# A change to a kernel

A Trainium2 kernel in raw Bass. Each change is traced through the code before it is run; then its result is given, and at the end why.

## The inputs

From the reference program:

~~~python
D_MODEL = 1024
BATCH = 1
SEQ = 512
DEPTH = 1
DEC_BATCH = 1
DEC_SEQ = 32
PAST_LEN = 256
CHUNK = 64
EPS = 1e-6
MLA_HEADS = 8
Q_LORA = 256
KV_LORA = 128
NOPE_DIM = 64
ROPE_DIM = 32
V_DIM = 64
ROPE_THETA = 10000.0
QBLK = 128
GLA_HEADS = 4
GLA_DK = 128
GLA_DV = 256
GATE_RANK = 16
GATE_TEMP = 16.0
GLA_BLOCK = 16
N_GROUPS = 4
EXPERTS_PER_GROUP = 8
N_EXPERTS = 32
TOP_K = 2
EXPERT_FF = 512
ROUTE_BLOCK = 128
IN_SPLITS = (Q_LORA, KV_LORA, ROPE_DIM, GLA_HEADS * GLA_DK, GLA_HEADS * GLA_DK, GLA_HEADS * GLA_DV, GATE_RANK, GLA_HEADS * GLA_DV, D_MODEL, D_MODEL)
IN_COLS = Q_LORA + KV_LORA + ROPE_DIM + 2 * GLA_HEADS * GLA_DK + 2 * GLA_HEADS * GLA_DV + GATE_RANK + 2 * D_MODEL
kernel_name = "streaming_mla_gla_hier_moe"
~~~

The reference program's inputs, by name, type and shape:

~~~text
x_prompt: float32 [1, 512, 1024]
x_sample: float32 [1, 32, 1024]
cache_ckv: float32 [1, 1, 256, 128]
cache_krope: float32 [1, 1, 256, 32]
state_gla: float32 [1, 1, 4, 128, 256]
w_in: float32 [1, 1024, 5552]
g_norm_mix: float32 [1, 1024]
g_qnorm: float32 [1, 256]
w_uq: float32 [1, 256, 768]
g_kvnorm: float32 [1, 128]
w_ukv: float32 [1, 128, 1024]
w_gate2: float32 [1, 16, 512]
b_gate2: float32 [1, 512]
g_gla_norm: float32 [1, 256]
w_branch_a: float32 [1, 512, 1024]
w_branch_b: float32 [1, 1024, 1024]
w_out: float32 [1, 1024, 1024]
g_norm_ffn: float32 [1, 1024]
w_router_group: float32 [1, 1024, 4]
b_router_group: float32 [1, 4]
w_router_expert: float32 [1, 1024, 32]
b_router_expert: float32 [1, 32]
w_exp_gate: float32 [1, 32, 1024, 512]
w_exp_up: float32 [1, 32, 1024, 512]
w_exp_down: float32 [1, 32, 512, 1024]
g_norm_final: float32 [1024]
~~~

## The kernel

This version passes the check below. Parts that the changes do not touch are left out, as marked.

~~~python
from contextlib import ExitStack
import numpy as np
import concourse.bass as bass
from concourse import mybir
ALU = mybir.AluOpType
ACT = mybir.ActivationFunctionType
AX = mybir.AxisListType
F32 = mybir.dt.float32
F32R = mybir.dt.float32r
BF16 = mybir.dt.bfloat16
U32 = mybir.dt.uint32
I32 = mybir.dt.int32
P = 128
D = 1024
SEQ, DEC, PAST = 512, 32, 256
TOK = SEQ + DEC
HALF = TOK // 2
NT = 5
ROWS = [P, P, P, P, DEC]
KD = D // P
EPS = 1e-6
HEADS, Q_LORA, KV_LORA, NOPE, ROPE, VD = 8, 256, 128, 64, 32, 64
QK = NOPE + ROPE
# ... lines 24 to 26 left out
GROUPS, PER_GROUP, NE, FF = 4, 8, 32, 512
SLOTS = 64
NMAIN = NE * SLOTS
NOVER = (2 * TOK) // (SLOTS + 1)
NBLK = NE + NOVER
PAIRS = NE // 2
NSETS = 3
ROUNDS = PAIRS // NSETS
assert ROUNDS * NSETS + 1 == PAIRS
SPARE = (NE - 3) % NSETS
# ... lines 37 to 42 stand in the diff
                  ("lr", RANK), ("gr", GH * DV), ("ga", D), ("gb", D)):
    COLS[_name] = _c
    _c += _n
# ... lines 46 to 53 stand in the diff
def shape_constants():
    c = np.zeros((P, NCONST), np.float32)
    def put(name, a):
        at, n = CONST_AT[name]
        c[:, at:at + n] = a
# ... lines 59 to 63 left out
    half = ROPE // 2
    inv = np.float32(10000.0) ** (-np.arange(half, dtype=np.float32) / np.float32(half))
    pos = np.concatenate([np.arange(SEQ), PAST + np.arange(DEC)]).astype(np.float32)
    ang = (pos[None, :] * inv[:, None].astype(np.float32)).astype(np.float32)
    rope = np.zeros((P, TOK), np.float32)
    rope[64:80] = rope[80:96] = np.cos(ang)
# ... lines 70 to 88 stand in the diff
def cum_bank(c):
    return 0 if c else 2 + EARLY_CUM % 2
ATT_FILL = [("gr", j) for j in range(EARLY_GR, 8)] + [("gq", j) for j in range(4)] + [("gk", j) for j in range(4)]
# ... lines 92 to 137 left out
OUT = outputs()
OUT_INDEX = {(k, j): n for n, (k, j, _) in enumerate(OUT)}
# ... lines 140 to 151 left out
class Steps:
    def __init__(self, eng, sem):
        self.eng, self.sem, self.n = eng, sem, 0
# ... lines 155 to 157 left out
    def settle(self):
        self.eng.wait_ge(self.sem, self.n)
# ... lines 160 to 184 left out
def _build(nc, t, ctx):
    def sem(name):
        return ctx.enter_context(nc.semaphore(name))
    def flat(name):
        return t[name].rearrange("a b c -> (a b) c")
    BASE = 16512
# ... lines 191 to 201 left out
    R = Region(BASE)
    X = R("x_rows", [P, NT, D])
    cst = R("cst", [P, NCONST])
    mean256 = R("mean256", [P, P])
    mean128 = R("mean128", [P, P])
    ones = R("ones", [P, P])
# ... lines 208 to 213 stand in the diff
    g_gla = R("g_gla", [P, 2])
    g_ffn = R("g_ffn", [P, KD])
    g_rows = R("g_rows", [P, KD])
    G_FIN = R.at
    g_fin = R("g_fin", [P, D])
    w_rt = R("w_rt", [P, KD, 64])
    b_rt = R("b_rt", [P, GROUPS + NE])
    W_G2 = R.at
    w_g2 = R("w_g2", [RANK + 1, GH * DK])
    st_x = R("st_x", [P, 6, NT])
    meta = R("meta", [1, NOVER + 1], I32)
    G1 = R("gather_at", [P, NBLK])
    S1 = R("scatter_at", [P, NBLK])
    gidx = R("gidx", [P, 1], U32)
    sidx = [R(f"sidx{n}", [P, 1], U32) for n in range(2)]
    gate = R("gate", [P, 2, NT])
    last_gates = R("last_gates", [P, NT, 2])
# ... lines 231 to 238 left out
    LAST = 229344
# ... lines 240 to 294 left out
    S_smp = nc.alloc_sbuf_tensor_at("S_smp", [P, GH, DV], F32, offset=LAST - 4096)
    grs = nc.alloc_sbuf_tensor_at("grs", [P, 8, TOK], F32, offset=BASE)
    G2 = Region(GS)
    lmin = G2("lmin", [P, NT, GH * DK])
# ... lines 299 to 304 stand in the diff
    MG0 = N_.at
    sg2 = nc.alloc_sbuf_tensor_at("sg2", [P, TOK], F32, offset=N_.at)
    osq = [N_(f"osq{n}", [P, 2, TOK]) for n in range(2)]
    ors = [N_(f"ors{n}", [P, TOK]) for n in range(2)]
# ... lines 309 to 315 left out
    E_ = Region(YT)
    yT = E_("yT", [P, 8, TOK])
    mg_hi = E_("mg_hi", [P, 8, TOK], F32R)
# ... lines 319 to 325 stand in the diff
    hg = K_("hg", [P, 2, FF])
    hT2 = K_("hT2", [P, 2, 4, SLOTS])
    yo = K_("yo", [P, 2, FF])
    W_ = Region(K_.at)
    parts = [W_(f"we{n}", [P, 4096]) for n in range(3 * NSETS)]
    we = [parts[1:4], parts[4:7], [parts[0], parts[7], parts[8]]]
    PART = 16384
    assert K_.at + PART >= HT and K_.at + 6 * PART <= YT and K_.at + 7 * PART <= MG and W_.at >= F_.at
    RT = W_.at
# ... lines 335 to 347 stand in the diff
    assert [parts.index(p) for p in we[SPARE]] == [0, 7, 8]
    def gate_home(n, j):
        return sg1 if n else sg0 if j < EARLY_A else sg2
    def con(name, rows=P):
        at, n = CONST_AT[name]
        return cst[0:rows, at:at + n]
    proj = ctx.enter_context(nc.psum_tensor("proj", [P, 2, 2, 512], F32))
    bank = ctx.enter_context(nc.psum_tensor("bank", [P, 4, 512], F32))
    rows = nc.dram_tensor("token_rows", (TOK, D), F32, kind="Internal").ap()
# ... lines 357 to 366 left out
    proj_read = [sem(f"proj_read{n}") for n in range(2)]
# ... lines 368 to 377 left out
    last_gates_ready = sem("last_gates_ready")
# ... lines 379 to 393 left out
    proj_done = sem("proj_done")
# ... lines 395 to 436 left out
    ob_high = sem("ob_high")
    ob_ready = sem("ob_ready")
# ... lines 439 to 450 stand in the diff
    rt_exp_in = sem("rt_exp_in")
    rt_exp_out = sem("rt_exp_out")
# ... lines 453 to 460 stand in the diff
    xsb_set = sem("xsb_set")
    dispatched = sem("dispatched")
    all_stored = sem("all_stored")
    more_idx = sem("more_idx")
    meta_ready = sem("meta_ready")
# ... lines 466 to 494 left out
    def chunk_views(L, c):
# ... lines 496 to 501 left out
        return (part(0, n0).rearrange("p (h s l) -> p h s l", h=GH, s=ns),
                part(n0, n1).rearrange("p (h s l) -> p h s l", h=GH, s=ns),
                part(n0 + n1, n1).rearrange("p (h l) -> p h l", h=GH),
                late[:, 0:n1].rearrange("p (h l) -> p h l", h=GH),
# ... lines 506 to 533 stand in the diff
        return (bank[:, 0:2, :], proj[:, 0, :, :], bank[:, 2:4, :], proj[:, 1, :, :])[i % 4]
    def x2_source(i):
        return bank[:, 0:2, :] if i in (0, 3) else proj[:, OUT_INDEX["x2", i] % 2, :, :]
    block = ctx.enter_context(nc.Block())
    @block.sync
    def _(sp):
        def weight_source(n):
            kind, j = WT[n]
            dst = raw[n % NRAW]
            if kind == "kr":
                d3 = dst[:, :].rearrange("p (k c) -> p k c", k=KD)
                src = w_in.rearrange("(k p) c -> p k c", p=P)
# ... lines 546 to 548 left out
            if kind == "uq":
                d4 = dst[:, :].rearrange("p (k h c) -> p k h c", k=2, h=4)
                src = w_uq.rearrange("(k p) (h c) -> p k h c", p=P, c=QK)
# ... lines 552 to 638 left out
        full, rest = divmod(NE - NSETS - 3, 2 * NSETS)
# ... lines 640 to 686 left out
    def _(pool):
# ... lines 688 to 698 left out
        def low_output(h):
            two = slice(2 * h, 2 * h + 2)
            pool.wait_ge(ob_high, h + 1)
            nc.gpsimd.tensor_tensor(ob_lo[:, two, :], gqk[:, two, :], ob_hi[:, two, :].bitcast(F32),
                                    ALU.subtract).then_inc(ob_ready, 1)
        def gate_output(h):
            two = slice(2 * h, 2 * h + 2)
            pool.wait_ge(osq_ready, h + 1)
            nc.gpsimd.tensor_tensor(gqk[:, two, :], gqk[:, two, :], grs[:, two, :], ALU.mult).then_inc(og_gated, 1)
# ... lines 708 to 722 left out
        def scatter(s, done):
            pool.indirect_dma_start(out=ys[:, :], out_offset=bass.IndirectOffsetOnAxis(ap=sidx[s][:, 0:1], axis=0),
# ... lines 725 to 736 stand in the diff
        pool.wait_ge(ys_zeroed, 16)
        pool.wait_ge(gidx_ready, 2)
        pool.sem_inc(dispatched, 1)
        gather(xsb, P, xs_loaded)
        def put(it, u):
            pool.wait_ge(yo_ready, it * (2 * NSETS) + u + 1)
            pool.sem_inc(dispatched, 1)
            scatter(u % 2, ys_stored[u % 2])
        def pair(it, m):
# ... lines 746 to 748 left out
            if not last_pair(it, m):
                pool.wait_ge(gidx_ready, it * NSETS + m + 3)
                pool.sem_inc(dispatched, 1)
# ... lines 752 to 754 left out
        pool.wait_ge(meta_ready, 1)
# ... lines 756 to 774 left out
    def _(pe):
        ident = con("ident")
# ... lines 777 to 837 left out
        for half in range(2):
# ... lines 839 to 843 left out
        for half in range(2):
# ... lines 845 to 942 left out
        for c in range(NT):
            L = ROWS[c]
# ... lines 945 to 951 left out
        def decays(c):
            L = ROWS[c]
# ... lines 954 to 980 left out
        for c in range(NT):
            L = ROWS[c]
# ... lines 983 to 1026 left out
            mm.then_inc(proj_done, 1)
        def o_mean(h):
# ... lines 1029 to 1034 left out
            mm.then_inc(proj_done, 1)
# ... lines 1036 to 1047 left out
        for j in range(EARLY_A, 8):
            for kind in ("ga", "wa", "gb", "wb"):
                product(kind, j)
# ... lines 1051 to 1073 stand in the diff
                out = proj[:, slot, :, :]
# ... lines 1075 to 1113 stand in the diff
        def up(s, cols, wg, wu, done, half=None):
            for k in range(KD):
                if half and k in (0, KD // 2):
# ... lines 1117 to 1127 left out
        def down(s, wd, done, half=None):
# ... lines 1129 to 1144 left out
        def pair(it, m):
# ... lines 1146 to 1148 left out
            for s in range(2):
# ... lines 1150 to 1155 left out
                    go_down(it, u - 1)
                if s:
                    turn_rows(it * (16 * NSETS) + 16 * m + 32)
# ... lines 1159 to 1164 stand in the diff
        pe.wait_ge(meta_ready, 1)
        n_more = pe.value_load(meta[0:1, NOVER:NOVER + 1], min_val=0, max_val=NOVER)
        with pe.If(n_more > 0):
# ... lines 1168 to 1192 left out
        def last_rows(s, i, start, stop):
            r = ROWS[i]
            out = pick_out(i)
            for half in range(2):
                rows_ = slice(64 * half, 64 * half + 64)
# ... lines 1198 to 1246 left out
    def _(act):
        step = Steps(act, act_seq)
# ... lines 1249 to 1254 left out
        def out_of(kind, j):
            o = OUT_INDEX[kind, j]
            act.wait_ge(proj_done, o + 1)
            w = OUT[o][2]
            if w is not None and LAST_OUT[w] == o and w + NHIGH < len(WT):
                high(w + NHIGH)
            return o, proj[:, o % 2, :, 0:HALF]
        def halves(ap):
            return ap.rearrange("p (a b) -> p a b", a=2)
# ... lines 1264 to 1287 left out
        o, ps = out_of("kv", 0)
        nc.scalar.copy(halves(kvr[:, :]), ps)
        nc.scalar.activation(halves(kvs[:, :]), ps, ACT.Square).then_inc(proj_read[o % 2], 1)
        o, ps = out_of("kr", 0)
# ... lines 1292 to 1368 left out
        for c in range(NT):
            L = ROWS[c]
# ... lines 1371 to 1373 left out
        for func, scale, bias in ((ACT.Exp, -1.0, 0.0), (ACT.Ln, 1.0, 1.0)):
# ... lines 1375 to 1378 left out
        def copy_decays(c):
            L = ROWS[c]
# ... lines 1381 to 1386 left out
        def exponentials(c):
            L = ROWS[c]
# ... lines 1389 to 1406 left out
        def gate_value(n, kind, j):
            o, ps = out_of(kind, j)
# ... lines 1409 to 1412 left out
        for c in range(NT):
            L = ROWS[c]
# ... lines 1415 to 1431 left out
            src = proj[:, o % 2, :, :].rearrange("p a (n l) -> p (a n) l", n=4)[:, :, 0:L]
# ... lines 1433 to 1437 left out
        def o_root(h):
            o, ps = out_of("om", h)
# ... lines 1440 to 1442 left out
        def o_high(h):
            act.wait_ge(og_ready, h + 1)
            nc.scalar.copy(ob_hi[:, 2 * h:2 * h + 2, :], gqk[:, 2 * h:2 * h + 2, :]).then_inc(ob_high, 1)
        ogo = OUT_INDEX["og", 4]
        act.wait_ge(proj_read[ogo % 2], ogo // 2 + 1)
# ... lines 1448 to 1465 left out
        for j in range(8):
            if j >= EARLY_A:
                gate_value(0, "ga", j)
# ... lines 1469 to 1494 stand in the diff
            nc.scalar.activation(v, v, ACT.Exp).then_inc(rt_exp_out, 1)
        def pair(it, m):
            for s in range(2):
                act.wait_ge(up_done, it * (2 * NSETS) + 2 * m + s + 1)
                nc.scalar.activation(hg[0:SLOTS, s, :], proj[0:SLOTS, s, 0, :], ACT.Silu).then_inc(silu_done, 1)
        run_pairs(act, pair)
        act.wait_ge(meta_ready, 1)
        n_more = act.value_load(meta[0:1, NOVER:NOVER + 1], min_val=0, max_val=NOVER)
        with act.If(n_more > 0):
            act.wait_ge(hT2_done, NE - 2)
            with act.Fori(0, NOVER) as b:
                with act.If(b < n_more):
                    act.wait_ge(more_up, b + 1)
                    nc.scalar.activation(hg[0:SLOTS, 0, :], proj[0:SLOTS, 0, 0, :], ACT.Silu).then_inc(more_silu, 1)
        act.wait_ge(up_done, NE - 1)
        nc.scalar.activation(hg[0:SLOTS, 0, :], proj[0:SLOTS, 0, 0, :], ACT.Silu).then_inc(silu_done, 1)
        act.wait_ge(hT2_done, NE - 1)
        nc.scalar.copy(hT2[:, 0, :, :], bank[:, 2, 0:4 * SLOTS].rearrange("p (k l) -> p k l", k=4)).then_inc(hT2_copied[0], 1)
        act.wait_ge(up_done, NE)
        nc.scalar.activation(hg[0:SLOTS, 1, :], proj[0:SLOTS, 1, 0, :], ACT.Silu).then_inc(silu_done, 1)
        act.wait_ge(all_stored, 1)
        act.wait_ge(down_done, NE - 1)
        nc.scalar.copy(yo[:, 0, :], proj[:, 0, 1, :]).then_inc(last_y, 1)
# ... lines 1518 to 1526 left out
    def _(dve):
        step = Steps(dve, dve_seq)
        v = nc.vector
        def out_of(kind, j):
            o = OUT_INDEX[kind, j]
            dve.wait_ge(proj_done, o + 1)
            return o, proj[:, o % 2, :, 0:HALF]
        def halves(ap):
            return ap.rearrange("p (a b) -> p a b", a=2)
# ... lines 1536 to 1545 left out
        v.memset(khigh[0:1, 64:P], BIG)
        v.memset(w_rt[:, :, GROUPS + NE:], 0.0)
# ... lines 1548 to 1553 stand in the diff
            r = ROWS[i]
            dve.wait_ge(x_rms, i + 1)
            inverse(st_x[0:r, 3, i:i + 1], st_x[0:r, 0, i:i + 1])
            v.tensor_scalar(xn[i % 2][0:r, :], X[0:r, i, :], st_x[0:r, 3, i:i + 1], None, ALU.mult).then_inc(xn_ready, 1)
# ... lines 1558 to 1560 left out
        for i in range(NT):
            r = ROWS[i]
            dve.wait_ge(xT_ready, i + 1)
            for b in range(2):
                src = bank[:, 2 * (i % 2) + b, :].rearrange("p (k c) -> p k c", k=4)[:, :, 0:r]
                last = v.tensor_tensor(hT_f[i][:, 4 * b:4 * b + 4, 0:r], src,
                                       g_mix[:, 4 * b:4 * b + 4].unsqueeze(2).to_broadcast([P, 4, r]), ALU.mult)
            last.then_inc(hTf_ready, 1)
# ... lines 1569 to 1583 left out
        for dst, c0, n in ((0, 0, SEQ), (SEQ + PAST, SEQ, DEC)):
            last = v.scalar_tensor_tensor(ckvA[:, dst:dst + n], kvr[:, c0:c0 + n], g_kv[:, 0:1], rk[:, c0:c0 + n],
# ... lines 1586 to 1589 left out
        def rotate(src, outs, done):
# ... lines 1591 to 1594 left out
            for dst, c0, n in outs:
                last = v.tensor_tensor(dst, rtmp[64:96, 0, c0:c0 + n], rtmp[64:96, 1, c0:c0 + n], ALU.add)
# ... lines 1597 to 1611 left out
        for n in range(2):
            for a in range(2):
                last = v.tensor_copy(kcat[n][64:96, a, :], kpeA[64:96, :])
# ... lines 1615 to 1648 left out
        for c in range(NT):
            L = ROWS[c]
# ... lines 1651 to 1656 left out
        def exponents(c):
            L = ROWS[c]
# ... lines 1659 to 1674 left out
        def decayed(c):
            L = ROWS[c]
# ... lines 1677 to 1687 left out
        for j in range(8):
            dve.wait_ge(gvT_done, j + 1)
            v.tensor_copy(vtok[:, 0:4, j * P:(j + 1) * P], bank[:, j % 2, :].rearrange("p (i l) -> p i l", i=4))
            v.tensor_copy(vtok[0:DEC, 4, j * P:(j + 1) * P], bank[0:DEC, 2 + j % 2, 0:P]).then_inc(vtok_ready, 1)
# ... lines 1692 to 1695 left out
        def new_state(c):
# ... lines 1697 to 1702 left out
            else:
                if c == 4:
                    dve.wait_ge(state_loaded, 16)
                for h in range(GH):
                    step(v.scalar_tensor_tensor(state[:, h, :], state[:, h, :], exD[:, h, :], new[:, h, :], ALU.mult, ALU.add))
# ... lines 1708 to 1713 stand in the diff
        def branch(n, j):
            g = OUT_INDEX[("ga", "gb")[n], j]
            dve.wait_ge(proj_read[g % 2], g // 2 + 1)
            o, ps = out_of(("wa", "wb")[n], j)
            dst = mtmp if n else msum[j]
            v.tensor_tensor(halves(dst[:, :]), ps, halves(gate_home(n, j)[:, :]), ALU.mult).then_inc(proj_read[o % 2], 1)
            dve.wait_ge(proj_read[o % 2], o // 2 + 1)
        for c in range(NT):
            L = ROWS[c]
# ... lines 1723 to 1725 left out
            v.tensor_tensor(att[0:L, :, 0:L], bank[0:L, 1, :].rearrange("p (h l) -> p h l", h=GH)[:, :, 0:L],
                            con("causal")[0:L, 0:L].unsqueeze(1).to_broadcast([L, GH, L]), ALU.mult).then_inc(att_masked, 1)
# ... lines 1728 to 1734 left out
        def normed_output(h):
            o = OUT_INDEX["om", h]
            r2 = ors[h % 2]
            dve.wait_ge(proj_read[o % 2], o // 2 + 1)
# ... lines 1739 to 1741 left out
            for n in range(2):
                last = v.scalar_tensor_tensor(og[:, n, :], og[:, n, :], g_gla[:, n:n + 1], r2[:, :], ALU.mult, ALU.mult)
            last.then_inc(og_ready, 1)
# ... lines 1745 to 1752 left out
        for j in range(8):
# ... lines 1754 to 1756 left out
            step(v.tensor_tensor(mtmp[:, :], mtmp[:, :], msum[j][:, :], ALU.add))
            step.settle()
            step(v.tensor_copy(mg_hi[:, j, :], mtmp[:, :]))
# ... lines 1760 to 1885 stand in the diff
            row_ = proj[:, s, :, :].rearrange("p a b -> p (a b)")[:, 0:TOK]
            last = v.scalar_tensor_tensor(pick[s][:, :], numbers, G1[:, NE - 2 + s:NE - 1 + s], row_, ALU.is_equal, ALU.mult)
        last.then_inc(picks_ready, 1)
        def gated(s, done):
            v.tensor_tensor(hg[0:SLOTS, s, :], hg[0:SLOTS, s, :], proj[64:64 + SLOTS, s, 0, :], ALU.mult).then_inc(done, 1)
        def hidden_copy(s, done):
            v.tensor_copy(hT2[:, s, :, :], bank[:, 2 + s, 0:4 * SLOTS].rearrange("p (k l) -> p k l", k=4)).then_inc(done, 1)
        def turned_rows(done):
            for b in range(2):
                last = v.tensor_tensor(xsT[:, 4 * b:4 * b + 4, :], bank[:, b, :].rearrange("p (k l) -> p k l", k=4),
                                       g_rows[:, 4 * b:4 * b + 4].unsqueeze(2).to_broadcast([P, 4, P]), ALU.mult)
            last.then_inc(done, 1)
        def rows_out(it, u):
# ... lines 1899 to 1905 left out
            v.tensor_scalar(sidx[s][:, :], S1[:, cols], 1.0, None, ALU.mult).then_inc(yo_ready, 1)
# ... lines 1907 to 1946 left out
        for i in range(3):
            last = v.tensor_scalar(second[:, i, :], con("ident"), gate[:, 1, i + 1:i + 2], None, ALU.mult)
# ... lines 1949 to 2002 left out
    for n, src in (("g_mix_cols", "g_norm_mix"), ("g_q_cols", "g_qnorm"), ("g_kv_cols", "g_kvnorm"), ("g_gla_cols", "g_gla_norm"),
                   ("g_ffn_cols", "g_norm_ffn")):
# ... lines 2005 to 2013 left out
~~~

## The check

Each version is built for the chip and then run in the instruction-level simulator with its race detector on. The run must end, and the outputs must be finite and agree with the reference within bounds. A version can fail by a data race, a semaphore race, a deadlock, NaN or inf, wrong values, a read of memory that it has not written, or a refusal by the build. The simulator fills memory that was never written with NaN and refuses most reads of bytes that still belong to an earlier tile.

## Change 1, to the kernel above

~~~diff
--- before.py
+++ after.py
@@ -37,6 +37,9 @@
 KEYS = SEQ + PAST + DEC
 BIG = 1e30
 EXP_CAP = 80.0
+ROUND = 1.5 * 2.0 ** 29
+VACANT = 1024
+assert SLOTS == 64 and VACANT >= TOK
 COLS = {}
 _c = 0
 for _name, _n in (("cq", Q_LORA), ("kv", KV_LORA), ("kr", ROPE), ("gq", GH * DK), ("gk", GH * DK), ("gv", GH * DV),
@@ -46,8 +49,8 @@
 CONST_AT = {}
 _c = 0
 for _name, _n in (("ident", P), ("tri16", P), ("causal", P), ("before", P), ("rope", TOK), ("iota4", GROUPS),
-                  ("iota32", NE), ("base", NE), ("steps", 8), ("blocks", NOVER), ("valid", NT), ("lane", P), ("iota_blk", NBLK), ("blk_start", NBLK - 1), ("tok_p", NT), ("tok_i", NT),
-                  ("half", 1)):
+                  ("iota32", NE), ("over_base", NE), ("round", NE), ("blocks", NOVER), ("neg_lane", SLOTS), ("iota_blk", NBLK),
+                  ("token", NT), ("half", 1)):
     CONST_AT[_name] = (_c, _n)
     _c += _n
 NCONST = _c
@@ -70,19 +73,14 @@
     rope[96:112], rope[112:128] = -np.sin(ang), np.sin(ang)
     put("rope", rope)
     put("iota4", np.arange(GROUPS) - 64.0)
-    put("iota32", np.arange(NE) - 64.0)
-    put("base", np.arange(NE) * float(SLOTS))
-    put("steps", np.arange(1, 9) * float(SLOTS))
-    put("blocks", np.arange(NOVER) * 1.0)
-    valid = np.ones((P, NT), np.float32)
-    valid[DEC:, NT - 1] = 0.0
-    put("valid", valid)
-    put("lane", r[None, :] % SLOTS)
-    put("iota_blk", np.arange(NBLK) * 1.0)
-    put("blk_start", np.arange(1, NBLK) * float(SLOTS))
-    put("tok_p", (r[:, None] + 1) * valid)
-    put("tok_i", np.arange(NT) * float(P) * valid)
-    put("half", (r[:, None] >= SLOTS) - 4.0)
+    put("iota32", np.arange(NE) * 1.0)
+    put("over_base", NMAIN - SLOTS - np.arange(NE) * float(SLOTS))
+    put("round", np.full(NE, ROUND))
+    put("blocks", np.arange(NOVER) * float(SLOTS))
+    put("neg_lane", -1.0 * np.arange(SLOTS))
+    put("iota_blk", ROUND + np.arange(NBLK) * float(SLOTS))
+    put("token", r[:, None] + P * np.arange(NT) - float(VACANT))
+    put("half", 1.0 * (r[:, None] >= SLOTS))
     return c
 EARLY_GR = 4
 EARLY_CUM = 4
@@ -208,6 +206,9 @@
     eps_col = R("eps_col", [P, 1])
     qlow = R("qlow", [1, P], BF16)
     khigh = R("khigh", [1, P], BF16)
+    before_b = R("before_b", [P, P], BF16)
+    ones_b = R("ones_b", [P, P], BF16)
+    shift_b = R("shift_b", [1, NE], BF16)
     g_mix = R("g_mix", [P, KD])
     g_q = R("g_q", [P, 2])
     g_kv = R("g_kv", [P, 1])
@@ -299,6 +300,7 @@
     N_ = Region(AFTER_OA)
     ob_lo = N_("ob_lo", [P, 8, TOK], F32R)
     ob_hi = N_("ob_hi", [P, 8, TOK], F32R)
+    AFTER_OB = N_.at
     sg1 = N_("sg1", [P, TOK])
     mtmp = N_("mtmp", [P, TOK])
     late_sums = [N_(f"msum{n}", [P, TOK]) for n in (3, 4, 5)]
@@ -319,7 +321,6 @@
     mg_lo = E_("mg_lo", [P, 8, TOK], F32R)
     F_ = Region(MG)
     h2 = F_("h2", [P, NT, D])
-    lgT = F_("lgT", [64, TOK])
     K_ = Region(RING)
     xsb = K_("xsb", [P, D])
     xsT = K_("xsT", [P, KD, P])
@@ -335,13 +336,14 @@
     M_ = Region(RING + 4096)
     slotF = M_("slotF", [P, 2, NT])
     blkF = M_("blkF", [P, 2, NT])
-    over_blk = M_("over_blk", [P, 2 * NT, NBLK - 1])
-    is_blk = M_("is_blk", [P, 2 * NT, NBLK])
-    q_p = M_("q_p", [P, 2 * NT, NBLK], BF16)
-    q_i = M_("q_i", [P, 2 * NT, NBLK], BF16)
-    q_c = M_("q_c", [P, NT, NBLK], BF16)
-    lanes = M_("lanes", [P, 2 * NT, P], BF16)
-    vacant = M_("vacant", [P, NBLK])
+    neg_lane = M_("neg_lane", [P, 2, NT])
+    token_at = M_("token_at", [P, 2 * NT, NBLK])
+    second_at = M_("second_at", [P, NT, NBLK])
+    lanes = M_("lanes", [P, 2 * NT, SLOTS])
+    SQ = W_.at - 3 * PART
+    x_sums = nc.alloc_sbuf_tensor_at("x_sums", [P, TOK], F32, offset=SQ)
+    x_squares = nc.alloc_sbuf_tensor_at("x_squares", [P, TOK], F32, offset=SQ + TOK * 4)
+    assert SQ >= AFTER_OB - 8 * TOK * 4 and SQ + 2 * TOK * 4 <= AFTER_OB
     assert M_.at <= K_.at
     zc_at = (W_.at - 9 * PART, W_.at - 9 * PART + PART // 2, W_.at - 2 * PART, W_.at - 3 * PART // 2, W_.at - PART)
     zc = [nc.alloc_sbuf_tensor_at(f"zc{n}", [P, 2, D], F32, offset=at) for n, at in enumerate(zc_at)]
@@ -439,12 +441,11 @@
     mg_ready = sem("mg_ready")
     w_rt_ready = sem("w_rt_ready")
     x2T_read = sem("x2T_read")
-    logits_done = sem("logits_done")
-    lgT_copied = sem("lgT_copied")
+    x2_summed = sem("x2_summed")
     lg_done = sem("lg_done")
     x2_turned = sem("x2_turned")
     x2_squared = sem("x2_squared")
-    x2_ready = sem("x2_ready")
+    x2_copied = sem("x2_copied")
     x2_rms = sem("x2_rms")
     x2_inv = sem("x2_inv")
     h2_ready = sem("h2_ready")
@@ -453,8 +454,8 @@
     chosen = sem("chosen")
     ranks_done = sem("ranks_done")
     rows_stored = sem("rows_stored")
-    blk_ready = sem("blk_ready")
-    onehots_i_ready = sem("onehots_i_ready")
+    second_ready = sem("second_ready")
+    second_done = sem("second_done")
     onehots_ready = sem("onehots_ready")
     maps_done = sem("maps_done")
     gidx_ready = sem("gidx_ready")
@@ -506,28 +507,30 @@
                 late[:, GH * P:GH * P + GH].rearrange("p (h l) -> p h l", h=GH))
     T_ = Region(RT)
     LG = T_("LG", [P, NT, GROUPS + NE])
-    r5 = [T_(f"r5_{n}", [P, NT])[:, :] for n in range(4)]
+    rE = T_("rE", [P, NT, NE])[:, :, :]
+    rT = T_("rT", [P, NT, NE])[:, :, :]
+    chosen_rank = T_("chosen_rank", [P, 2, NT, NE])[:, :, :, :]
+    picks = T_("picks", [P, NT, NE], BF16)
+    top = T_("top", [P, NT, 8])
+    top_at = T_("top_at", [P, NT, 8], U32)
     rG = T_("rG", [P, NT, GROUPS])[:, :, :]
     rOG = T_("rOG", [P, NT, GROUPS])[:, :, :]
     rPen = T_("rPen", [P, NT, GROUPS])[:, :, :]
-    rE = T_("rE", [P, NT, NE])[:, :, :]
-    rT = T_("rT", [P, NT, NE])[:, :, :]
-    O1 = T_("O1", [P, NT, NE])[:, :, :]
-    O2 = T_("O2", [P, NT, NE])[:, :, :]
-    picks = T_("picks", [P, NT, NE])
-    rank = T_("rank", [P, NT, NE])[:, :, :]
-    base = T_("tile_base", [P, NT + 1, NE])
+    O = T_("O", [P, 2, NT, NE], BF16)[:, :, :, :]
+    r5 = [T_(f"r5_{n}", [P, NT])[:, :] for n in range(3)]
     rd = T_("rd", [P, NT])[:, :]
-    cum = [T_(f"cum{n}", [P, NE])[:, :] for n in range(2)]
-    nb = T_("nb", [P, NE])[:, :]
-    nb8 = T_("nb8", [P, NE, 8])[:, :, :]
+    expert = T_("expert", [P, 2, NT])
+    both_gates = T_("both_gates", [P, 2, NT, 2])[:, :, :, :]
+    extra = T_("extra", [P, NE])[:, :]
+    over = T_("over", [P, NE])[:, :]
+    starts = T_("starts", [P, NE + 1])
     nbe = T_("nbe", [1, NOVER, NE])[:, :, :]
-    bef = T_("bef", [1, NOVER])[:, :]
+    bef = T_("bef", [1, NOVER + 1])
     assert T_.at <= LAST, T_.at
     U_ = Region(RT)
     pick = [U_(f"pick{s}", [P, TOK]) for s in range(2)]
     xsb2 = U_("xsb2", [P, D])
-    assert U_.at <= T_.at
+    assert U_.at <= LAST
     numbers = con("rope")
     second = nc.alloc_sbuf_tensor_at("second", [P, 3, P], F32, offset=W_G2)
     def pick_out(i):
@@ -725,12 +728,6 @@
                                     in_=yo[:, s, :], in_offset=None, bounds_check=4 * TOK - 1, oob_is_err=False)\
                 .then_inc(done, 16)
         pool.sem_inc(more_free, 1)
-        pool.wait_ge(blk_ready, 1)
-        for c in range(2):
-            nc.gpsimd.tensor_tensor(q_i[:, c * NT:(c + 1) * NT, :], is_blk[:, c * NT:(c + 1) * NT, :],
-                                    con("tok_i").unsqueeze(2).to_broadcast([P, NT, NBLK]), ALU.mult)
-        nc.gpsimd.tensor_tensor(q_c[:, :, :], is_blk[:, NT:, :], con("valid").unsqueeze(2).to_broadcast([P, NT, NBLK]),
-                                ALU.mult).then_inc(onehots_i_ready, 1)
         pool.wait_ge(rows_stored, 16 * NT)
         pool.wait_ge(gidx_ready, 1)
         gather(xsb, P, xs_loaded)
@@ -1051,23 +1048,35 @@
         for i in range(NT):
             pe.wait_ge(rows_loaded[i], 32)
         pe.wait_ge(w_rt_ready, 1)
+        NL = GROUPS + NE
+        pe.matmul(bank[:, 2, 0:NT * 64], ident, w_rt[:, 0, NL:NL + 1].to_broadcast([P, NT * 64]), start=True, stop=False)
         def logits(j):
-            pe.wait_ge(x2T_read, j + 1)
-            for half in range(2):
-                mm = pe.matmul(bank[0:64, 2 + half, 0:HALF], w_rt[:, j, :], yT[:, j, half * HALF:(half + 1) * HALF],
-                               start=(j == 0), stop=(j == KD - 1))
-            if j == KD - 1:
-                mm.then_inc(logits_done, 1)
+            pe.wait_ge(x2T_read, j + 1 if j < 7 else 9)
+            for i in range(NT):
+                r = ROWS[i]
+                pe.matmul(bank[0:r, 2, i * 64:i * 64 + NL], yT[:, j, i * P:i * P + r], w_rt[:, j, 0:NL],
+                          start=False, stop=False)
+        def squares_sum(src, stop):
+            for i in (4, 0, 1, 2, 3):
+                r = ROWS[i]
+                mm = pe.matmul(bank[0:r, 2, i * 64 + NL:i * 64 + NL + 1], src[:, i * P:i * P + r], ones[:, 0:1],
+                               start=False, stop=(stop and i == 3))
+            if stop:
+                mm.then_inc(lg_done, 1)
         for j in range(8):
             product("wo", j)
             if j >= 1:
                 logits(j - 1)
+        pe.wait_ge(x2_summed, 1)
+        squares_sum(x_sums, False)
         logits(7)
+        pe.wait_ge(x2_squared, 2)
+        squares_sum(x_squares, True)
         def x2_rows(i):
             r = ROWS[i]
             if i in (0, 3):
                 if i:
-                    pe.wait_ge(x2_ready, 1)
+                    pe.wait_ge(x2_copied, 1)
                 out = bank[:, 0:2, :]
             else:
                 _, slot = take("x2", i)
@@ -1075,39 +1084,47 @@
             for j in range(8):
                 mm = pe.transpose(out[0:r, j // 4, (j % 4) * P:(j % 4 + 1) * P], yT[:, j, i * P:i * P + r], ident)
             mm.then_inc(x2_turned, 1)
-        for i in range(3):
+        for i in range(4):
             x2_rows(i)
-        pe.wait_ge(lgT_copied, 1)
+        pe.wait_ge(chosen, 1)
+        rank = bank[:, 3, 0:NT * NE]
+        totals = bank[:, 3, NT * NE:(NT + 1) * NE]
+        pe.matmul(rank, before_b[:, :], picks[:, :, :].rearrange("p i e -> p (i e)"), start=True, stop=False)
+        for i in range(4):
+            pe.matmul(bank[:, 3, (i + 1) * NE:NT * NE].rearrange("p (i e) -> p i e", e=NE), ones_b[:, :],
+                      picks[:, i:i + 1, :].to_broadcast([P, 4 - i, NE]), start=False, stop=(i == 3))
+        pe.matmul(totals, ones_b[0:1, :], shift_b[0:1, :], start=True, stop=False)
         for i in range(NT):
             r = ROWS[i]
-            mm = pe.transpose(bank[0:r, 2, i * 64:(i + 1) * 64], lgT[:, i * P:i * P + r], ident[0:64, 0:64])
-        mm.then_inc(lg_done, 1)
-        for i in range(3, NT):
-            x2_rows(i)
-        pe.wait_ge(chosen, 1)
-        pe.wait_ge(x2_ready, NT)
-        Mf = picks[:, :, :].rearrange("p i e -> p (i e)")
-        pe.matmul(bank[:, 0, 0:NT * NE], con("before"), Mf, start=True, stop=True)
-        pe.matmul(bank[:, 1, 0:NT * NE], ones[:, :], Mf, start=True, stop=True).then_inc(ranks_done, 1)
-        pe.wait_ge(onehots_ready, 2)
-        pe.wait_ge(onehots_i_ready, 1)
-        at = bank[:, 3, 0:NBLK]
-        for n in range(2 * NT):
-            pe.matmul(at, lanes[:, n, :], q_p[:, n, :], start=(n == 0), stop=False)
-            mm = pe.matmul(at, lanes[:, n, :], q_i[:, n, :], start=False, stop=(n == 2 * NT - 1))
+            mm = pe.matmul(totals, ones_b[0:r, :], picks[0:r, i, :], start=False, stop=(i == NT - 1))
+        mm.then_inc(ranks_done, 1)
+        x2_rows(4)
+        def on_lanes(out, n, r, values, start, stop):
+            for half in range(2):
+                rows_ = slice(half * SLOTS, (half + 1) * SLOTS)
+                mm = pe.matmul(out[rows_], lanes[0:r, n, :], values, start=start, stop=stop)
+            return mm
+        at = bank[:, 2, 0:NBLK]
+        for c in range(2):
+            pe.wait_ge(onehots_ready, c + 1)
+            for i in range(NT):
+                r = ROWS[i]
+                n = c * NT + i
+                mm = on_lanes(at, n, r, token_at[0:r, n, :], n == 0, n == 2 * NT - 1)
+        mm.then_inc(maps_done, 1)
+        pe.wait_ge(second_ready, 1)
         for i in range(NT):
-            mm = pe.matmul(bank[:, 2, 0:NBLK], lanes[:, NT + i, :], q_c[:, i, :], start=(i == 0), stop=(i == NT - 1))
-        mm.then_inc(maps_done, 1)
+            r = ROWS[i]
+            mm = on_lanes(bank[:, 3, 0:NBLK], NT + i, r, second_at[0:r, i, :], i == 0, i == NT - 1)
+        mm.then_inc(second_done, 1)
         pe.wait_ge(proj_read[0], len([o for o in range(len(OUT)) if o % 2 == 0]))
         pe.wait_ge(proj_read[1], len([o for o in range(len(OUT)) if o % 2 == 1]))
-        pe.wait_ge(gidx_ready, 1)
         pe.wait_ge(last_gates_ready, 1)
         for s in range(2):
             row = proj[:, s, :, :].rearrange("p a b -> p (a b)")
             for i in range(NT):
                 r = ROWS[i]
-                mm = pe.matmul(row[:, i * P:i * P + r], last_gates[0:r, i, s:s + 1].to_broadcast([r, P]), ident[0:r, 0:r],
-                               start=True, stop=True)
+                mm = pe.transpose(row[:, i * P:i * P + r], last_gates[0:r, i, s:s + 1].to_broadcast([r, P]), ident[0:r, 0:r])
             mm.then_inc(gate_rows_done, 1)
         def turned(rows_):
             return rows_[:, :].rearrange("l (p k) -> l k p", k=KD)
@@ -1159,6 +1176,7 @@
                 pe.wait_ge(consts_set, 1)
                 pe.wait_ge(act_done[s], it * NSETS + m + 1)
                 turn_hidden(s, hT2_done)
+        pe.wait_ge(x2_copied, NT)
         turn_rows(16)
         run_pairs(pe, pair)
         go_down(ROUNDS - 1, 2 * NSETS - 1)
@@ -1469,26 +1487,41 @@
                 out_of("wa", j)
             gate_value(1, "gb", j)
             out_of("wb", j)
-        for j in range(8):
+        nc.scalar.activation(st_x[:, 1, :], st_x[:, 1, :], ACT.Sqrt)
+        for j in range(7):
             o, ps = out_of("wo", j)
             nc.scalar.copy(halves(yT[:, j, :]), ps).then_inc(x2T_read, 1)
             act.wait_ge(x2T_read, j + 1)
             act.sem_inc(proj_read[o % 2], 1)
-        act.wait_ge(logits_done, 1)
-        nc.scalar.copy(halves(lgT[:, :]), bank[0:64, 2:4, 0:HALF]).then_inc(lgT_copied, 1)
-        for i in range(NT):
+        o, ps = out_of("wo", 7)
+        nc.scalar.copy(yT[:, 7, 0:HALF], ps[:, 0, :]).then_inc(x2T_read, 1)
+        act.wait_ge(x2T_read, 9)
+        act.sem_inc(proj_read[o % 2], 1)
+        act.wait_ge(x2_summed, 1)
+        nc.scalar.activation(x_squares[:, 0:HALF], yT[:, 7, 0:HALF], ACT.Square).then_inc(x2_squared, 1)
+        act.wait_ge(lg_done, 1)
+        sums = bank[:, 2, 0:NT * 64].rearrange("p (i c) -> p i c", i=NT)[:, :, GROUPS + NE]
+        nc.scalar.activation(st_x[:, 1, :], sums, ACT.Sqrt, scale=1.0 / D, bias=eps_col[:, :]).then_inc(x2_rms, 1)
+        act.wait_ge(x2_inv, 1)
+        def normed_row(i):
             r = ROWS[i]
             act.wait_ge(x2_turned, i + 1)
-            step(nc.scalar.activation(h2[0:r, i, :].rearrange("p (a b) -> p a b", a=2), x2_source(i)[0:r], ACT.Square,
-                                      accum_out=st_x[0:r, 1, i:i + 1]))
-            step.settle()
-            act.sem_inc(x2_squared, 1)
-        nc.scalar.activation(st_x[:, 1, :], st_x[:, 1, :], ACT.Sqrt, scale=1.0 / D, bias=eps_col[:, :]).then_inc(x2_rms, 1)
-        act.wait_ge(x2_inv, 1)
-        for i in range(NT):
+            nc.scalar.mul(h2[0:r, i, :].rearrange("p (a b) -> p a b", a=2), x2_source(i)[0:r], st_x[0:r, 4, i:i + 1])\
+                .then_inc(h2_ready, 1)
+        def plain_row(i):
             r = ROWS[i]
-            act.wait_ge(x2_ready, i + 1)
-            nc.scalar.mul(h2[0:r, i, :], X[0:r, i, :], st_x[0:r, 4, i:i + 1]).then_inc(h2_ready, 1)
+            nc.scalar.copy(X[0:r, i, :].rearrange("p (a b) -> p a b", a=2), x2_source(i)[0:r]).then_inc(x2_copied, 1)
+            if i not in (0, 3):
+                act.wait_ge(x2_copied, i + 1)
+                act.sem_inc(proj_read[OUT_INDEX["x2", i] % 2], 1)
+        normed_row(0)
+        plain_row(0)
+        normed_row(1)
+        plain_row(1)
+        for i in range(2, NT):
+            normed_row(i)
+        for i in range(2, NT):
+            plain_row(i)
         for n in range(2):
             act.wait_ge(rt_exp_in, n + 1)
             v = (rG, rd)[n]
@@ -1548,6 +1581,8 @@
         v.memset(st_x[:, 1, :], 1.0)
         v.memset(caches[:, 1, :, 0:64], 0.0)
         v.memset(caches[:, 1, :, 96:P], 0.0)
+        v.memset(ones_b[:, :], 1.0)
+        v.memset(shift_b[0:1, :], 0.5 - SLOTS / 2 - 1.0)
         v.memset(S_smp[:, 0:2, :], 0.0)
         v.memset(glr[0:RANK + 1, :], 1.0).then_inc(consts_set, 1)
         def normed(i):
@@ -1708,6 +1743,7 @@
             step.settle()
             v.nop().then_inc(S_ready, 1)
             dve.sem_inc(proj_read[o % 2], 1)
+        step(v.tensor_copy(before_b[:, :], con("before")))
         dve.wait_ge(sides_loaded, 96)
         v.tensor_tensor(w_rt[:, :, :], w_rt[:, :, :], g_ffn[:, :].unsqueeze(2).to_broadcast([P, KD, 64]), ALU.mult)\
             .then_inc(w_rt_ready, 1)
@@ -1760,126 +1796,111 @@
             step.settle()
             v.tensor_tensor(mg_lo[:, j, :], mtmp[:, :], mg_hi[:, j, :].bitcast(F32), ALU.subtract).then_inc(mg_ready, 1)
             dve.wait_ge(mg_ready, j + 1)
-        dve.wait_ge(proj_done, OUT_INDEX["wo", 7] + 1)
-        step(v.memset(LG[:, :, :], 0.0))
-        for i in range(NT):
-            r = ROWS[i]
-            dve.wait_ge(x2_squared, i + 1)
-            v.tensor_copy(X[0:r, i, :].rearrange("p (a b) -> p a b", a=2), x2_source(i)[0:r]).then_inc(x2_ready, 1)
-            if i not in (0, 3):
-                dve.wait_ge(x2_ready, i + 1)
-                dve.sem_inc(proj_read[OUT_INDEX["x2", i] % 2], 1)
+        def run(ins):
+            step(ins)
+            step.settle()
+        for j in range(7):
+            dve.wait_ge(x2T_read, j + 1)
+            run(v.tensor_tensor(x_squares[:, :] if j else x_sums[:, :], yT[:, j, :], yT[:, j, :], ALU.mult))
+            if j:
+                run(v.tensor_tensor(x_sums[:, :], x_sums[:, :], x_squares[:, :], ALU.add))
+        dve.sem_inc(x2_summed, 1)
+        o, ps = out_of("wo", 7)
+        v.tensor_copy(yT[:, 7, HALF:TOK], ps[:, 1, :]).then_inc(x2T_read, 1)
+        dve.wait_ge(x2T_read, 9)
+        v.tensor_tensor(x_squares[:, HALF:TOK], yT[:, 7, HALF:TOK], yT[:, 7, HALF:TOK], ALU.mult).then_inc(x2_squared, 1)
+        step(v.memset(starts[:, 0:1], 0.0))
         dve.wait_ge(x2_rms, 1)
         v.reciprocal(st_x[:, 4, :], st_x[:, 1, :]).then_inc(x2_inv, 1)
         dve.wait_ge(x2_inv, 1)
-        dve.wait_ge(lg_done, 1)
         raw_logits = bank[:, 2, 0:NT * 64].rearrange("p (i c) -> p i c", i=NT)[:, :, 0:GROUPS + NE]
-        for r, a, b in ((P, 0, 4), (DEC, 4, 5)):
-            step(v.tensor_tensor(LG[0:r, a:b, :], raw_logits[0:r, a:b], st_x[0:r, 4, a:b].unsqueeze(2).to_broadcast([r, b - a, GROUPS + NE]),
-                                 ALU.mult))
-        step.settle()
-        for r, a, b in ((P, 0, 4), (DEC, 4, 5)):
-            step(v.tensor_tensor(LG[0:r, a:b, :], LG[0:r, a:b, :], b_rt[0:r, :].unsqueeze(1).to_broadcast([r, b - a, GROUPS + NE]),
-                                 ALU.add))
-        step.settle()
         def bc(ap, n):
             return ap.unsqueeze(2).to_broadcast([P, NT, n])
         def row(name, n):
             return con(name).unsqueeze(1).to_broadcast([P, NT, n])
-        def run(ins):
-            step(ins)
-            step.settle()
+        def two(ap):
+            return ap.unsqueeze(1).to_broadcast([P, 2, NT, NE])
         def first_max(out, val, m, iota, n):
             run(v.tensor_tensor(out, val, bc(m, n), ALU.is_equal))
             run(v.tensor_tensor(out, out, row(iota, n), ALU.mult))
             run(v.tensor_reduce(r5[2], out, AX.X, ALU.min))
             run(v.tensor_tensor(out, row(iota, n), bc(r5[2], n), ALU.is_equal))
+        run(v.tensor_tensor(LG[:, :, :], raw_logits, bc(st_x[:, 4, :], GROUPS + NE), ALU.mult))
+        run(v.tensor_tensor(LG[:, :, :], LG[:, :, :], b_rt[:, :].unsqueeze(1).to_broadcast([P, NT, GROUPS + NE]), ALU.add))
         G_, E_l = LG[:, :, 0:GROUPS], LG[:, :, GROUPS:]
         run(v.tensor_reduce(r5[0], G_, AX.X, ALU.max))
         v.tensor_tensor(rG, G_, bc(r5[0], GROUPS), ALU.subtract).then_inc(rt_exp_in, 1)
         first_max(rOG, G_, r5[0], "iota4", GROUPS)
         run(v.tensor_scalar(rPen, rOG, 1.0, BIG, ALU.subtract, ALU.mult))
-        em = rE.rearrange("p i (g e) -> p i g e", g=GROUPS)
-        run(v.tensor_tensor(em, E_l.rearrange("p i (g e) -> p i g e", g=GROUPS),
-                            rOG.unsqueeze(3).to_broadcast([P, NT, GROUPS, PER_GROUP]), ALU.mult))
-        run(v.tensor_tensor(em, em, rPen.unsqueeze(3).to_broadcast([P, NT, GROUPS, PER_GROUP]), ALU.add))
-        run(v.tensor_reduce(r5[0], rE, AX.X, ALU.max))
-        first_max(O1, rE, r5[0], "iota32", NE)
-        run(v.tensor_scalar(rT, O1, -2.0 * BIG, None, ALU.mult))
-        run(v.tensor_tensor(rE, rE, rT, ALU.add))
-        run(v.tensor_reduce(r5[1], rE, AX.X, ALU.max))
-        first_max(O2, rE, r5[1], "iota32", NE)
-        v.tensor_tensor(rd, r5[1], r5[0], ALU.subtract).then_inc(rt_exp_in, 1)
-        run(v.tensor_tensor(rT, O1, O2, ALU.add))
-        v.tensor_tensor(picks[:, :, :], rT, bc(con("valid"), NE), ALU.mult).then_inc(chosen, 1)
-        dve.wait_ge(rt_exp_out, 2)
-        run(v.tensor_reduce(r5[2], rG, AX.X, ALU.add))
-        run(v.tensor_scalar(r5[3], rd, 1.0, None, ALU.add))
-        run(v.tensor_tensor(r5[3], r5[3], r5[2], ALU.mult))
-        run(v.reciprocal(gate[:, 0, :], r5[3]))
-        run(v.tensor_tensor(gate[:, 1, :], gate[:, 0, :], rd, ALU.mult))
+        run(v.tensor_tensor(rE.rearrange("p i (g e) -> p i g e", g=GROUPS), E_l.rearrange("p i (g e) -> p i g e", g=GROUPS),
+                            rPen.unsqueeze(3).to_broadcast([P, NT, GROUPS, PER_GROUP]), ALU.add))
+        for i in range(NT):
+            step(v.max(top[:, i, :], rE[:, i, :]))
+        step.settle()
+        for i in range(NT):
+            step(v.max_index(top_at[:, i, :], top[:, i, :], rE[:, i, :]))
+        step.settle()
+        run(v.tensor_copy(expert[:, :, :], top_at[:, :, 0:2].rearrange("p i c -> p c i")))
+        run(v.tensor_tensor(O, con("iota32").unsqueeze(1).unsqueeze(1).to_broadcast([P, 2, NT, NE]),
+                            expert[:, :, :].unsqueeze(3).to_broadcast([P, 2, NT, NE]), ALU.is_equal))
+        v.tensor_tensor(picks[:, :, :], O[:, 0], O[:, 1], ALU.add).then_inc(chosen, 1)
+        v.tensor_tensor(rd, top[:, :, 1], top[:, :, 0], ALU.subtract).then_inc(rt_exp_in, 1)
         dve.wait_ge(ranks_done, 1)
-        totals = bank[:, 1, 0:NT * NE].rearrange("p (i e) -> p i e", i=NT)
-        run(v.memset(base[:, 0, :], 0.0))
-        for i in range(NT):
-            run(v.tensor_tensor(base[:, i + 1, :], base[:, i, :], totals[:, i, :], ALU.add))
-        run(v.tensor_tensor(rank, bank[:, 0, 0:NT * NE].rearrange("p (i e) -> p i e", i=NT), base[:, 0:NT, :], ALU.add))
-        run(v.tensor_tensor(nb8, base[:, NT, :].unsqueeze(2).to_broadcast([P, NE, 8]),
-                            con("steps").unsqueeze(1).to_broadcast([P, NE, 8]), ALU.is_gt))
-        run(v.tensor_reduce(cum[0], nb8, AX.X, ALU.add))
-        run(v.tensor_copy(nb, cum[0]))
-        for n, sh in enumerate((1, 2, 4, 8, 16)):
-            a, b_ = cum[n % 2], cum[(n + 1) % 2]
-            step(v.tensor_copy(b_[:, 0:sh], a[:, 0:sh]))
-            run(v.tensor_tensor(b_[:, sh:], a[:, sh:], a[:, 0:NE - sh], ALU.add))
-        end = cum[1]
-        run(v.tensor_tensor(cum[0], end, nb, ALU.subtract))
-        run(v.tensor_scalar(cum[0], cum[0], float(SLOTS), float(NMAIN - SLOTS), ALU.mult, ALU.add))
-        run(v.tensor_tensor(cum[0], cum[0], con("base"), ALU.subtract))
-        run(v.tensor_scalar(rT, rank, float(SLOTS), None, ALU.is_ge))
-        run(v.tensor_tensor(rT, rT, cum[0].unsqueeze(1).to_broadcast([P, NT, NE]), ALU.mult))
-        run(v.tensor_tensor(rank, rank, row("base", NE), ALU.add))
-        run(v.tensor_tensor(rank, rank, rT, ALU.add))
-        for c, O in enumerate((O1, O2)):
-            run(v.tensor_tensor(rT, O, rank, ALU.mult))
-            run(v.tensor_reduce(slotF[:, c, :], rT, AX.X, ALU.add))
+        rank = bank[:, 3, 0:NT * NE].rearrange("p (i e) -> p i e", i=NT)
+        totals = bank[:, 3, NT * NE:(NT + 1) * NE]
+        run(v.tensor_scalar(extra, totals, 0.5 - SLOTS / 2, ROUND, ALU.max, ALU.add))
+        run(v.tensor_tensor_scan(starts[:, 1:NE + 1], extra, con("round"), 0.0, ALU.add, ALU.subtract))
+        run(v.tensor_tensor(over, starts[:, 0:NE], con("over_base"), ALU.add))
+        run(v.scalar_tensor_tensor(rT, rank, float(SLOTS), over.unsqueeze(1).to_broadcast([P, NT, NE]), ALU.is_ge, ALU.mult))
+        run(v.tensor_tensor(rT, rT, rank, ALU.add))
+        run(v.tensor_tensor(chosen_rank, O, two(rT), ALU.mult))
+        run(v.tensor_reduce(slotF[:, :, :], chosen_rank, AX.X, ALU.add))
+        run(v.scalar_tensor_tensor(slotF[:, :, :], expert[:, :, :], float(SLOTS), slotF[:, :, :], ALU.mult, ALU.add))
         NC = 2 * NT
         def cross(ap, n):
             return ap.rearrange("p c i -> p (c i)").unsqueeze(2).to_broadcast([P, NC, n])
-        def along(name, n):
-            return con(name).unsqueeze(1).to_broadcast([P, NC, n])
-        run(v.tensor_tensor(over_blk[:, :, :], cross(slotF[:, :, :], NBLK - 1), along("blk_start", NBLK - 1), ALU.is_ge))
-        run(v.tensor_reduce(blkF[:, :, :].rearrange("p c i -> p (c i)"), over_blk[:, :, :], AX.X, ALU.add))
-        step(v.scalar_tensor_tensor(slotF[:, :, :], blkF[:, :, :], -float(SLOTS), slotF[:, :, :], ALU.mult, ALU.add))
-        v.tensor_tensor(is_blk[:, :, :], cross(blkF[:, :, :], NBLK), along("iota_blk", NBLK), ALU.is_equal).then_inc(blk_ready, 1)
-        dve.wait_ge(blk_ready, 1)
-        v.tensor_tensor(lanes[:, :, :], cross(slotF[:, :, :], P), along("lane", P), ALU.is_equal)
+        run(v.tensor_scalar(blkF[:, :, :], slotF[:, :, :], 0.5 - SLOTS / 2, ROUND, ALU.add, ALU.add))
+        run(v.scalar_tensor_tensor(neg_lane[:, :, :], blkF[:, :, :], ROUND, slotF[:, :, :], ALU.subtract, ALU.subtract))
+        step(v.tensor_tensor(lanes[:, :, :], cross(neg_lane[:, :, :], SLOTS), con("neg_lane").unsqueeze(1).to_broadcast([P, NC, SLOTS]),
+                             ALU.is_equal))
         for c in range(2):
-            mine = slice(c * NT, (c + 1) * NT)
-            v.tensor_tensor(q_p[:, mine, :], is_blk[:, mine, :], bc(con("tok_p"), NBLK), ALU.mult).then_inc(onehots_ready, 1)
-        run(v.tensor_tensor(nbe, end[0:1, :].unsqueeze(1).to_broadcast([1, NOVER, NE]),
-                            con("blocks", 1).unsqueeze(2).to_broadcast([1, NOVER, NE]), ALU.is_le))
-        run(v.tensor_reduce(bef, nbe, AX.X, ALU.add))
-        run(v.tensor_scalar(bef, bef, float(NE - 1), None, ALU.min))
-        run(v.tensor_copy(meta[0:1, 0:NOVER], bef))
-        v.tensor_copy(meta[0:1, NOVER:NOVER + 1], end[0:1, NE - 1:NE]).then_inc(meta_ready, 1)
+            for i in range(NT):
+                last = v.tensor_scalar(token_at[:, c * NT + i, :], con("iota_blk"), blkF[:, c, i:i + 1], con("token")[:, i:i + 1],
+                                       ALU.is_equal, ALU.mult)
+            step.settle()
+            last.then_inc(onehots_ready, 1)
+        v.tensor_tensor(second_at[:, :, :], blkF[:, 1, :].unsqueeze(2).to_broadcast([P, NT, NBLK]),
+                        con("iota_blk").unsqueeze(1).to_broadcast([P, NT, NBLK]), ALU.is_equal).then_inc(second_ready, 1)
         dve.wait_ge(maps_done, 1)
-        token, choice = bank[:, 3, 0:NBLK], bank[:, 2, 0:NBLK]
-        run(v.tensor_scalar(vacant[:, :], token, 0.0, 4.0 * D, ALU.is_equal, ALU.mult))
-        run(v.scalar_tensor_tensor(G1[:, :], token, -1.0, vacant[:, :], ALU.add, ALU.add))
+        token, choice = bank[:, 2, 0:NBLK], bank[:, 3, 0:NBLK]
+        for s in range(2):
+            lane = slice(s * SLOTS, (s + 1) * SLOTS)
+            last = v.tensor_scalar(gidx[lane, :], token[lane, s:s + 1], float(VACANT), None, ALU.add)
+        last.then_inc(gidx_ready, 1)
+        run(v.tensor_scalar(G1[:, :], token, float(VACANT), None, ALU.add))
         def gather_numbers(q, done):
             for s in range(2):
                 cols = bass.ds(q * 2 + s, 1) if not isinstance(q, int) else slice(2 * q + s, 2 * q + s + 1)
                 lane = slice(s * SLOTS, (s + 1) * SLOTS)
                 last = v.tensor_scalar(gidx[lane, :], G1[lane, cols], 1.0, None, ALU.mult)
             last.then_inc(done, 1)
-        gather_numbers(0, gidx_ready)
-        run(v.scalar_tensor_tensor(S1[:, :], choice, 2.0, vacant[:, :], ALU.mult, ALU.add))
-        run(v.scalar_tensor_tensor(S1[:, :], token, 4.0, S1[:, :], ALU.mult, ALU.add))
-        run(v.tensor_scalar(S1[:, :], S1[:, :], con("half"), None, ALU.add))
-        for c, O in enumerate((O1, O2)):
-            run(v.tensor_tensor(rT[:, :, 2 * c:2 * c + 2], O[:, :, NE - 2:NE], bc(gate[:, c, :], 2), ALU.mult))
-        v.tensor_tensor(last_gates[:, :, :], rT[:, :, 0:2], rT[:, :, 2:4], ALU.add).then_inc(last_gates_ready, 1)
+        dve.wait_ge(rt_exp_out, 2)
+        run(v.tensor_reduce(r5[1], rG, AX.X, ALU.add))
+        run(v.scalar_tensor_tensor(r5[2], rd, 1.0, r5[1], ALU.add, ALU.mult))
+        run(v.reciprocal(gate[:, 0, :], r5[2]))
+        run(v.tensor_tensor(gate[:, 1, :], gate[:, 0, :], rd, ALU.mult))
+        run(v.tensor_tensor(both_gates, O[:, :, :, NE - 2:NE], gate[:, :, :].unsqueeze(3).to_broadcast([P, 2, NT, 2]), ALU.mult))
+        v.tensor_tensor(last_gates[:, :, :], both_gates[:, 0], both_gates[:, 1], ALU.add).then_inc(last_gates_ready, 1)
+        run(v.tensor_tensor(nbe, starts[0:1, 1:NE + 1].unsqueeze(1).to_broadcast([1, NOVER, NE]),
+                            con("blocks", 1).unsqueeze(2).to_broadcast([1, NOVER, NE]), ALU.is_le))
+        run(v.tensor_reduce(bef[0:1, 0:NOVER], nbe, AX.X, ALU.add))
+        step(v.tensor_scalar(bef[0:1, 0:NOVER], bef[0:1, 0:NOVER], float(NE - 1), None, ALU.min))
+        run(v.tensor_scalar(bef[0:1, NOVER:NOVER + 1], starts[0:1, NE:NE + 1], 1.0 / SLOTS, None, ALU.mult))
+        v.tensor_copy(meta[0:1, :], bef[0:1, :]).then_inc(meta_ready, 1)
+        run(v.tensor_scalar(S1[:, :], G1[:, :], 4.0, con("half"), ALU.mult, ALU.add))
+        dve.wait_ge(second_done, 1)
+        run(v.scalar_tensor_tensor(S1[:, :], choice, 2.0, S1[:, :], ALU.mult, ALU.add))
+        dve.wait_ge(meta_ready, 1)
         dve.wait_ge(late_loaded, 32)
         for s in range(2):
             dve.wait_ge(gate_rows_done, s + 1)
~~~

### Trace

1. The diff, in order.
   - Constants: ROUND and VACANT are added. CONST_AT is reshaped, with `token`, `over_base`, `round` and `neg_lane` new and `half` shifted.
   - New BF16 tiles `before_b`, `ones_b`, `shift_b`. `lgT` goes. The M_ tiles are replaced, and `x_sums`/`x_squares` are placed at SQ.
   - Semaphores x2_summed, x2_copied, second_ready and second_done replace logits_done, lgT_copied, x2_ready, blk_ready and onehots_i_ready.
   - The T_ tiles are rearranged, and U_ is asserted against LAST.
   - Pool loses its one-hot products.
   - PE: logits go directly to token rows in bank 2, row sums to column 36, ranks and totals to bank 3, maps to banks 2 and 3.
   - ACT takes the X copies, the h2 scaling from PSUM and half of the last `wo`.
   - DVE: squares, max/max_index, scan and rounding by ROUND.

2. Space. NBLK is 48. M_ holds about 120 + 1920 + 960 + 2560 bytes after RING+4096, far below `M_.at <= K_.at`. Constants shrink from 327 to 230 columns in the changed group (388 bytes), and the three new tiles add about 576. Old T_ came to roughly 9 KB and fitted before LAST. U_ is 2·2176 + 4096 = 8448, so it still ends inside the old T_ extent up to a shift of some 200 bytes. New T_ is about 7.5 KB. This closes by count.

3. Bank 2 accumulation. The first matmul uses `w_rt[:, 0, NL:NL+1]`, which `v.memset(w_rt[:, :, GROUPS + NE:], 0.0)` cleared and g_ffn multiplied. It writes zeros over 128 partitions × 320 columns with start=True. Is a later start=False legal for r = 32? The Trainium skill's PSUM page says a matmul without first_mm adds where the bit is set, and all bits are set here. Tile 4, rows 32 to 127, stay zero, so sqrt(eps) and LG = b_rt are finite there. No NaN arises.

4. x2T_read. ACT gives 1 to 7. At j = 7 ACT and DVE each give one, so `9` needs both. Can DVE's increment satisfy `logits(6)`'s wait for 7 early? DVE's own loop waits for 7 before reaching `out_of("wo", 7)`, so it cannot. Nobody waits for 8. ACT frees proj_read only after 9, which covers DVE's read. The two halves of `ps` lie in different banks.

5. Squares. j = 0 writes x_sums; j = 1 to 6 write x_squares and add, each settled; then x2_summed. ACT writes columns 0 to 271 only after x2_summed, DVE writes 272 to 543 in its own order. PE waits `x2_squared, 2` before the second sum. The sum over eight j is complete.

6. SQ placement. W_.at − 3·PART equals K_.at + 6·PART, which is parts[6]. Can an expert weight load land there while the sums live? The assert puts SQ in ob_hi, whose products precede `wo` on PE. The DMA into parts[6] and its wait are in the left-out sync lines; YT is left out too. The printed asserts place the part at or before YT and its end at or before MG, so a wait on x2_turned would be natural and would follow `squares_sum` on PE. This stays unproved, not found faulty.

7. x2 rows and deadlock. PE order: lg_done, x2 rows 0 to 3, chosen, ranks, row 4. Row 3 waits `x2_copied, 1`, given by plain_row(0). Row 4 takes a proj slot; ACT runs plain_row(1) before normed_row(2), so the slot of row 1 is free if row 4 shares it. ACT's normed_row(4) waits x2_turned 5, reached after chosen and ranks; DVE needs ACT only for x2_rms by then. `rt_exp_out, 2` is waited on only after maps and gidx. No cycle appears.

8. Row transfer. ACT reads banks 0 and 1 while PE writes 2 and 3. PE's `x2_copied, NT` stands before turn_rows(16) reuses banks 0 and 1. The row copies into X are made by ACT alone now. h2's scale waits on x2_inv.

9. rPen is 0 or −1e30, so the chosen group's eight experts fill v.max's eight places. The expert index converts U32 to F32. O is BF16 0/1; picks is an elementwise sum, not a reduction. The three reductions of this part write F32.

10. Ranks. `before_b` @ picks, plus for i = 0 the ones product over columns 32 to 159 (4 tiles), i = 3 over 128 to 159. Totals start=True clears the bank 3 bits but not the data, as the PSUM page says, and rank has no later accumulation. Rows past 31 of tile 4 affect only later rows. `shift_b` is −32.5, exact in BF16. PE reads all three BF16 tiles after `chosen`, behind DVE settles.

11. Rounding. ROUND = 1.5·2^29 has spacing 64. Count 64 gives 31.5, hence 0; 65 gives 32.5, hence 64; 128 gives 95.5, hence 64; 0 is raised to −31.5, hence 0. The scan (state + extra) − ROUND stays exact. For rank ≥ 64: 64e + rank + starts + 1984 − 64e is the overflow slot. blkF of slot 64k+l adds l − 31.5, so it rounds to 64k; `iota_blk` matches exactly, and neg_lane = −l.

12. Maps. Each half writes 64 partitions, separate quadrants, so its start flag clears only its own. Bank 2's raw logits were read by settled DVE operations before onehots_ready; rank and totals before second_ready. Token − 1024 sums give a token after +1024. A vacant slot is 1024, and in S1 it gives at least 4096, past `4 * TOK - 1` = 2175. `4·token + 2·choice + half` equals the former numbering.

13. Removed waits. PE's `gidx_ready, 1` before the gate rows: last_gates_ready follows the settled G1 read. Pool still waits rows_stored and gidx_ready before gathering into xsb, which lies below M_. xsT overlaps slotF, but DVE rewrites it only after PE's turned rows, later than the map matmuls.

14. Overflow metadata. starts/64 gives the block count; ends ≤ 64b gives the expert; `meta` is 17 wide and `bef` is 17 wide. The step before the last run is covered by that run's settle.

15. Forecast. Arithmetic, bank reuse and semaphore counts close. The riskiest new access is x_sums/x_squares over parts[6], closed against the old tenant by PE order and against the new one only by a left-out wait. A pass is the likelier forecast, a race there being the main alternative.

Verdict before the run: it passes the check (chance of passing: 73 in 100).

### Result

The version passed the check. It also gave the right result on a Trainium2 chip.

## Why change 1 passed

A near version failed with a data race:

~~~text
PsumBankConflict: PSUM bank conflict (core 0): Activation READ(proj) and the earlier DVE READ(proj) both use PSUM bank 0, partitions 0-31, and nothing orders them: the earlier instruction is DVE instruction #428 and engine Activation is only synchronized with DVE instructions through #427.
Prior Instruction I-8263 : DVE TensorCopy wait:S[proj_done]>=101 out=[dt.float32@yT_158_set+3808:[[4352, 128], [1, 544]]] in=[dt.float32@proj_set:[[2048, 128], [512, 2], [1, 272]]]  update:S[x2T_read]++1
[cut]
~~~

From that version to this one (the hunks that bear on the fault; 3 others are left out):

~~~diff
--- before.py
+++ after.py
@@ -1052,5 +1052,5 @@
         pe.matmul(bank[:, 2, 0:NT * 64], ident, w_rt[:, 0, NL:NL + 1].to_broadcast([P, NT * 64]), start=True, stop=False)
         def logits(j):
-            pe.wait_ge(x2T_read, j + 1)
+            pe.wait_ge(x2T_read, j + 1 if j < 7 else 9)
             for i in range(NT):
                 r = ROWS[i]
@@ -1071,5 +1071,5 @@
         squares_sum(x_sums, False)
         logits(7)
-        pe.wait_ge(x2_squared, 1)
+        pe.wait_ge(x2_squared, 2)
         squares_sum(x_squares, True)
         def x2_rows(i):
@@ -1494,7 +1494,10 @@
             act.wait_ge(x2T_read, j + 1)
             act.sem_inc(proj_read[o % 2], 1)
+        o, ps = out_of("wo", 7)
+        nc.scalar.copy(yT[:, 7, 0:HALF], ps[:, 0, :]).then_inc(x2T_read, 1)
+        act.wait_ge(x2T_read, 9)
+        act.sem_inc(proj_read[o % 2], 1)
         act.wait_ge(x2_summed, 1)
-        o, ps = out_of("wo", 7)
-        nc.scalar.activation(halves(x_squares[:, :]), ps, ACT.Square).then_inc(x2_squared, 1)
+        nc.scalar.activation(x_squares[:, 0:HALF], yT[:, 7, 0:HALF], ACT.Square).then_inc(x2_squared, 1)
         act.wait_ge(lg_done, 1)
         sums = bank[:, 2, 0:NT * 64].rearrange("p (i c) -> p i c", i=NT)[:, :, GROUPS + NE]
@@ -1804,8 +1807,7 @@
         dve.sem_inc(x2_summed, 1)
         o, ps = out_of("wo", 7)
-        v.tensor_copy(halves(yT[:, 7, :]), ps).then_inc(x2T_read, 1)
-        dve.wait_ge(x2T_read, 8)
-        dve.wait_ge(x2_squared, 1)
-        dve.sem_inc(proj_read[o % 2], 1)
+        v.tensor_copy(yT[:, 7, HALF:TOK], ps[:, 1, :]).then_inc(x2T_read, 1)
+        dve.wait_ge(x2T_read, 9)
+        v.tensor_tensor(x_squares[:, HALF:TOK], yT[:, 7, HALF:TOK], yT[:, 7, HALF:TOK], ALU.mult).then_inc(x2_squared, 1)
         step(v.memset(starts[:, 0:1], 0.0))
         dve.wait_ge(x2_rms, 1)
~~~

The easiest place to break is the eighth `wo` result, which two engines now take from PSUM. `proj` is `[P, 2, 2, 512]` F32, so each 512-column part is one 2 KiB bank. ACT reads `ps[:, 0, :]` and DVE reads `ps[:, 1, :]`, which are different banks. The squares then read `yT[:, 7, ...]` in SBUF, each engine squaring its own half.

In the near version DVE copied all of `ps` while ACT squared all of `ps`. The message names the DVE TensorCopy (I-8263, waiting `S[proj_done]>=101`, output at offset 3808 = 7·544) and an Activation read of bank 0. Result 100 is even, so it is slot 0. The Activation read is likely the `ACT.Square`. Of DVE's signals ACT had last waited for `x2_summed`, which likely gives the "#427" in the message; the copy is #428.

The rule is in the message and in the Trainium skill's PSUM page: two engines may not use one bank and quadrant at once, and reads against reads count. The split needs the new counts: `9` on `x2T_read` guards the `proj_read` release and `logits(7)`, and `x2_squared, 2` guards the second sum. The near version on a chip: not run.

The trace in hindsight. The forecast was right. Step 4 decided it: "The two halves of `ps` lie in different banks". With step 5's split of the squares it closes the near version's fault, though step 15 ranked `parts[6]` as riskier.

Step 9 miscounts: "The three reductions of this part" – its lines, up to `chosen`, hold two `tensor_reduce` calls, into `r5[0]` and `r5[2]`; both are F32, so nothing changes.

The load into `parts[6]` (step 6) and the slot of row 4 (step 7, a conditional "if") rested on left-out lines. The simulator pass settles both for its run, without showing the wait. The space estimate of step 2 is settled by the build.

To carry over. When a change lets ACT and DVE both read one matmul result, check which PSUM bank and quadrant each reads and what orders them, since two reads of one bank also collide. Then recount every wait on the semaphores both now increment.
